# A change to a kernel

A Trainium2 kernel in raw Bass. Each change is traced through the code before it is run; then its result is given, and at the end why.

## The inputs

From the reference program:

~~~python
D_MODEL = 1024
BATCH = 1
SEQ = 256
DEPTH = 2
CHUNK = 64
Q_BLOCK = 128
MLA_HEADS = 8
MLA_NOPE = 64
MLA_ROPE = 32
MLA_V = 64
Q_LORA = 384
KV_LORA = 256
ROPE_THETA = 10000.0
SB_HEADS = 8
SB_DIM = 64
C_HEADS = 16
C_DIM = 64
LEFT_CHUNKS = 8
BAND = (LEFT_CHUNKS + 1) * CHUNK
REL_CLIP = 256
D_FF = -(-8 * D_MODEL // (3 * 256)) * 256
EVEN_IN = Q_LORA + KV_LORA + MLA_ROPE + 3 * SB_HEADS * SB_DIM
MIX_EVEN = MLA_HEADS * MLA_V + SB_HEADS * SB_DIM
MIX_ODD = C_HEADS * C_DIM
N_EVEN = (DEPTH + 1) // 2
N_ODD = DEPTH // 2
RMS_EPS = 1e-6
N_META = 16
HEAD_DIM = 64
A_Q_HEADS = D_MODEL // HEAD_DIM
A_KV_HEADS = A_Q_HEADS // 4
IDX_HEADS = 8
IDX_DIM = 64
B_HEADS = D_MODEL // HEAD_DIM
D_FF_2 = 4 * D_MODEL
BLOCK = 128
TOPK_MAX = 256
EPS = 1e-6
N_A = DEPTH // 2
N_B = DEPTH - N_A
A_Q_W = A_Q_HEADS * HEAD_DIM
A_KV_W = A_KV_HEADS * HEAD_DIM
IDX_Q_W = IDX_HEADS * IDX_DIM
A_IN_W = A_SPLITS[-1] + IDX_HEADS
B_W = B_HEADS * HEAD_DIM
KV_IN_W = 2 * B_W + B_HEADS
def setup_inputs(seed=0):
    out = dict(first_inputs(seed))
    for name, value in second_inputs(seed + 1).items():
        if name != "x":
            out[name + "_2"] = value
    return out
def setup_inputs(seed=0):
    import zlib
    import numpy as np
    out = dict(_drawn_inputs(seed))
    spreads = {}
    factors = {'ev_g_cq': 3.222,
     'ev_g_ckv': 2.731,
     'a_q_gain_2': 8.0,
     'a_k_gain_2': 8.0,
     'kv_norm_2': 8.0,
     'kv_k_gain_2': 8.0,
     'b_q_gain_2': 8.0}
    for name, (base, spread) in spreads.items():
        noise = np.random.default_rng([zlib.crc32(name.encode()), seed]).standard_normal(out[name].shape)
        drawn = base * np.exp(spread * noise) if base else spread * noise
        out[name] = __import__('jax').numpy.asarray(drawn.astype(out[name].dtype))
    for name, factor in factors.items():
        out[name] = (out[name] * factor).astype(out[name].dtype)
    return out
~~~

## The kernel

This version passes the check below. Parts that the changes do not touch are left out, as marked.

~~~python
import math
from contextlib import ExitStack
import concourse.bass as bass
import numpy as np
from concourse import mybir
ALU = mybir.AluOpType
ACT = mybir.ActivationFunctionType
AX = mybir.AxisListType
F32 = mybir.dt.float32
F32R = mybir.dt.float32r
BF16 = mybir.dt.bfloat16
P = 128
D = 1024
DC = D // P
META = 16
SEQ = 256
T = META + SEQ
# ... lines 18 to 21 left out
HD = 64
# ... lines 23 to 28 left out
NEG = -1e30
# ... lines 30 to 55 left out
MIX_AT = {u: START["mix"] + j for j, u in enumerate(MIX)}
# ... lines 57 to 61 left out
DSA = [("ki", 0)] + [("qi", j) for j in range(4)] + [("dk", j) for j in range(2)] + [("dv", j) for j in range(2)] + [
    ("dq", j) for j in range(8)]
GAINS = ["mix0", "ffn0", "mix1", "ffn1", "final", "attn0", "mlp0", "kvn", "attn1", "mlp1"]
GCOL = {name: DC * i for i, name in enumerate(GAINS)}
GCOL.update(cq=80, ckv=83, aq=85, ak=86, kk=87, bq=88, fb=89, aqt=90)
NG = 91
CONSTS = [("ident", 128), ("headones", 128), ("laterneg", 128), ("allneg", 128),
          ("rotm", 128), ("before", 256), ("causal", 128), ("cos", T), ("sin", T),
          ("cosm", SEQ), ("sinm", SEQ), ("latemask", 384), ("rep", 128), ("tailsel", 8)]
# ... lines 71 to 94 left out
        self.sem, self.done, self.it, self.per, self.here = sem, 0, None, 0, 0
# ... lines 96 to 107 left out
def program(nc, stream, xT, metaT, gains, consts, relh, decay, out):
    with ExitStack() as ctx:
        def sb(name, cols, dt=F32):
            return ctx.enter_context(nc.sbuf_tensor(name, [P, cols], dt))
        def sem(name):
            return ctx.enter_context(nc.semaphore(name))
# ... lines 114 to 130 left out
        bias = sb("bias_columns", 3)
# ... lines 132 to 136 left out
        wi = sb("wi", 30)
# ... lines 138 to 149 left out
        x2_t = area(V0 + T, 3 * T).rearrange("p (b t) -> p b t", b=3)
# ... lines 151 to 170 left out
        hqt = area(K0 + 2 * T, 16)
        tailrow = area(K0 + 2 * T + 16, 8)
# ... lines 173 to 188 left out
        def const(name):
            a, b = CCOL[name]
            return c_t[:, a:b]
# ... lines 192 to 203 left out
        bank = [ctx.enter_context(nc.psum_tensor(f"bank{i}", [P, 512], F32)) for i in range(8)]
# ... lines 205 to 218 left out
        late_meta = sem("late_meta")
        y_sq, y_stat, y_rstd, y_norm, y_cos, y_sin, y_turned, y_done = sems(
            "y_sq y_stat y_rstd y_norm y_cos y_sin y_turned y_done")
        y_swapped = sems("y_swapped0 y_swapped1 y_swapped2 y_swapped3")
        s_ready, s_max, p_exp, p_norm, pt_ready, pt_copied, o_ready, o_hi, o_lo = sems(
            "s_ready s_max p_exp p_norm pt_ready pt_copied o_ready o_hi o_lo")
        z_ready, z_log, z_split, z_masked, z_sum, z_arg, z_exp, z_w, z_o, z_ohi, z_olo = sems(
            "z_ready z_log z_split z_masked z_sum z_arg z_exp z_w z_o z_ohi z_olo")
        c_ready, c_stored, c_masked, meta_copied = sems("c_ready c_stored c_masked meta_copied")
        c_loaded = sems("c_loaded0 c_loaded1")
        rel_loaded = sems("rel_loaded0 rel_loaded1")
        lat_hi, lat_lo, lat_sq, lat_stat, lat_rstd, kr_rot, kr_done = sems(
            "lat_hi lat_lo lat_sq lat_stat lat_rstd kr_rot kr_done")
        m_cos, m_sin, m_qdone, m_turned, m_vstored, m_kdone = sems(
            "m_cos m_sin m_qdone m_turned m_vstored m_kdone")
# ... lines 234 to 239 stand in the diff
            "t_q t_gather t_s t_row t_max t_exp t_p t_pt t_pts t_o t_ohi t_olo")
        dve_chain, act_chain = sems("dve_chain act_chain")
        FIRST, WHOLE = slice(META, T), slice(0, T)
        def width(cols):
            return cols.stop - cols.start
        def split_hi(act, n, w=UNIT):
            s = n.mod(RING)
            act.wait_ge(w_loaded[s], (n.div(RING) + 1).times(16).value())
            if (n + (1 - RING)).c > 0:
                act.wait_ge(w_used, (n + (1 - RING)).value())
            act.activation(whi[:, s, 0:w], raw[:, s, 0:w], ACT.Copy).then_inc(w_hi, 1)
        def split_lo(dve, n, w=UNIT):
            s = n.mod(RING)
            dve.wait_ge(w_hi, (n + 1).value())
            dve.tensor_tensor(wlo[:, s, 0:w], raw[:, s, 0:w], whi[:, s, 0:w].bitcast(F32),
                              ALU.subtract).then_inc(w_lo, 1)
        def unit_mm(pe, n, dst, xhi, xlo, cols, chunks=DC, at=0, first=True, last=True, x=None, used=True, inside=None):
            s = n.mod(RING)
            pe.wait_ge(w_lo, (n + 1).value())
            for i in range(chunks):
# ... lines 260 to 268 left out
                mm = pe.matmul(dst, lo, a, start=False, stop=last and i == chunks - 1)
            if used:
                mm.then_inc(w_used, 1)
        def chunks_mm(pe, n, dst, xhi, xlo, cols, chunks, ready, first, last, used):
            s = n % RING
            pe.wait_ge(w_lo, n + 1)
            for i in chunks:
# ... lines 276 to 280 left out
                mm = pe.matmul(dst, lo, a, start=False, stop=last and i == chunks[-1])
            if used:
                mm.then_inc(w_used, 1)
# ... lines 284 to 286 left out
        def meta_act(act, m):
# ... lines 288 to 290 left out
            act.activation(uhi[:, m, 0:META], x, ACT.Copy, scale=gain("attn0", m)).then_inc(meta_hi, 1)
# ... lines 292 to 299 left out
        def norm_act(act, k, m, cols, name):
# ... lines 301 to 306 left out
            act.activation(uhi[:, m, cols], h[:, m, cols], ACT.Copy, scale=u_gain(k, name, m)).then_inc(u_hi, 1)
# ... lines 308 to 310 left out
            if k == BETWEEN:
                act.activation(x2_sq[:, m, cols], h[:, m, cols], ACT.Square, scale=gain(name, m)).then_inc(x2_squares, 1)
# ... lines 313 to 348 left out
        def norm_rstd(act, link, k, cols):
# ... lines 350 to 352 left out
            act.activation(lg[:, cols], bank[STAT][:, 0:width(cols)], ACT.Ln, scale=1.0 / D, bias=bias[:, 0:1]).then_inc(link.sem, 1)
            act.wait_ge(link.sem, link.next())
            if k != BETWEEN:
                act.activation(rstd[:, 0, cols], lg[:, cols], ACT.Exp, scale=-0.5).then_inc(rstd_ready, 1)
                return
            act.activation(x2_t[:, 0, FIRST], lg[:, FIRST], ACT.Exp, scale=-1.0).then_inc(x2_factor, 1)
            act.activation(rstd[:, 1, FIRST], lg[:, FIRST], ACT.Exp, scale=-0.5).then_inc(x2_factor, 1)
            act.wait_ge(x2_mean, 2)
            act.activation(x2_t[:, 2, :], x2_t[:, 1, :], ACT.Ln, scale=1.0 / D, bias=bias[:, 0:1]).then_inc(x2_log, 1)
            act.wait_ge(x2_logs, 1)
            act.activation(rstd[:, 0, :], x2_t[:, 2, :], ACT.Exp, scale=-0.5).then_inc(rstd_ready, 1)
        def between_dve(dve):
# ... lines 365 to 369 left out
            dve.tensor_copy(x2_t[:, 1, 0:META], bank[5][:, 0:META]).then_inc(x2_mean, 1)
            dve.wait_ge(x2_factor, 1)
            dve.tensor_tensor(x2_t[:, 1, FIRST], bank[5][:, FIRST], x2_t[:, 0, FIRST], ALU.mult).then_inc(x2_mean, 1)
            dve.wait_ge(x2_log, 1)
            dve.tensor_tensor(x2_t[:, 2, FIRST], x2_t[:, 2, FIRST], lg[:, FIRST], ALU.add).then_inc(x2_logs, 1)
# ... lines 375 to 392 left out
        def resid_act(act, link, name, kc, cols, norm, gname, ahead=0):
# ... lines 394 to 435 left out
        def swiglu_act(act, link, name, cols):
            with act.Fori(0, FC1 // 2) as it:
                link.enter(it, 4)
                n0, b0 = At(START[name], it, 4), At(BSTART[name], it, 4)
                for j in range(2):
# ... lines 441 to 443 left out
                    act.activation(e, gate[:, j, cols], ACT.Exp, scale=-1.0).then_inc(link.sem, 1)
                    act.wait_ge(link.sem, link.next())
                    act.activation(e, e, ACT.Ln, bias=bias[:, 1:2]).then_inc(link.sem, 1)
                    act.wait_ge(link.sem, link.next())
                    act.activation(e, e, ACT.Exp, scale=-1.0).then_inc(e_ready, 1)
# ... lines 449 to 530 left out
        def proj_pe(pe, name, kind, cols, norm, sum_norm=None, meanwhile=(), done=0, end=True):
# ... lines 532 to 534 left out
            def body(g, k, it, trips):
                def turn(j):
# ... lines 537 to 542 left out
                    if ta is not None:
                        pe.transpose(dst[0:META, 256:384], vy[:, (j + VTURN[name]) % 4, ta:ta + META], const("ident"))
                    pe.transpose(dst[:, 0:128], vy[:, (j + VTURN[name]) % 4, t0:t0 + 128], const("ident"))
                    pe.transpose(dst[:, 128:256], vy[:, (j + VTURN[name]) % 4, t1:t1 + 128], const("ident")).then_inc(v_turned, 1)
                def stat(j):
# ... lines 548 to 551 left out
                    pe.matmul(bank[5 + j % 2][:, 0:n_cols], const("headones"), ysq[:, j % 2, cols],
# ... lines 553 to 576 left out
        def proj_act(act, link, name, kind, cols, between=None, end=True):
            n_cols = width(cols)
            def body(g, k, it, trips):
                def rms(j):
# ... lines 581 to 585 left out
                    act.activation(lg[:, cols], bank[5 + j % 2][:, 0:n_cols], ACT.Ln, scale=1.0 / HD, bias=bias[:, 0:1]).then_inc(link.sem, 1)
                    act.wait_ge(link.sem, link.next())
                    act.activation(hr[:, j % 2, cols], lg[:, cols], ACT.Exp, scale=-0.5).then_inc(y_rstd, 1)
# ... lines 589 to 613 left out
        def late_turn_pe(pe, name, j, b, y):
# ... lines 615 to 617 left out
            if ta is not None:
                pe.transpose(dst[0:META, 256:384], y[:, ta:ta + META], const("ident"))
            pe.transpose(dst[:, 0:128], y[:, t0:t0 + 128], const("ident"))
            pe.transpose(dst[:, 128:256], y[:, t1:t1 + 128], const("ident")).then_inc(v_turned, 1)
# ... lines 622 to 633 left out
        def proj_dve(dve, link, name, kind, cols, first=None, scale=1.0, gcol=None, norm=0, between=None):
# ... lines 635 to 637 left out
            def body(g, k, it, trips):
# ... lines 639 to 644 left out
                for j in range(k):
# ... lines 646 to 648 left out
                    if kind == "plain":
                        dve.scalar_tensor_tensor(out=chunk_at(first, g + j, cols), in0=src, scalar=scale, in1=rstd[:, 0, cols],
# ... lines 651 to 681 left out
        def turn_pe(pe, a, i):
# ... lines 683 to 686 left out
            idn = const("ident")
# ... lines 688 to 709 left out
        def scale_dve(dve, link, a, i):
# ... lines 711 to 713 left out
            for t, (c0, w) in enumerate(((0, a.w0), (a.w0, a.w1))):
# ... lines 715 to 750 left out
        def pair_scores_pe(pe, a, s):
# ... lines 752 to 755 left out
            for i in pair:
                pe.matmul(sc[i % 2][:, 0:a.w0], a.q(i)[:, 0:128], a.k(i)[:, 0:a.w0], start=True, stop=True,
                          skip_group_check=True)
            for i in pair:
                pe.matmul(sc[i % 2][:, a.w0:a.w0 + a.w1], a.q(i)[:, 128:256], a.k(i)[:, 0:a.w1], start=True, stop=True,
                          skip_group_check=True).then_inc(s_ready, 1)
        def pair_values_pe(pe, a, s):
# ... lines 763 to 767 left out
            if a.pre:
                pe.wait_ge(meta_copied, s + 1)
                for i in pair:
                    pe.matmul(dst[i % 2][:, 0:256], a.va(i), probTA[:, 256 * (i % 2):256 * (i % 2) + 256], start=True, stop=False,
                              skip_group_check=True)
            for i in pair:
                pe.matmul(dst[i % 2][:, 0:256], a.v(i, 0), a.pt[:, i % 2, 0:256], start=not a.pre, stop=False, skip_group_check=True)
            for i in pair:
                mm = pe.matmul(dst[i % 2][:, 128:256], a.v(i, 1), a.pt[:, i % 2, 256:384], start=False, stop=True,
                               skip_group_check=True)
            mm.then_inc(o_ready, 1)
# ... lines 779 to 781 left out
        def biased_max_dve(dve, a, i):
# ... lines 783 to 797 left out
            for t, (c0, w) in enumerate(((0, a.w0), (a.w0, a.w1))):
                more = score[t][:, 0:w] if a is dsa else add[:, c0:c0 + w]
                c = 4 * (i // 2) + 2 * t + i % 2
                dve.tensor_tensor_reduce(out=a.bufs[i % a.n][:, c0:c0 + w], in0=sc[:, c0:c0 + w], in1=more,
                                         scale=nhq[:, c:c + 1] if a is dsa else -1.0, scalar=-NEG, op0=ALU.add, op1=ALU.min,
                                         accum_out=a.nmx[:, i % a.n, t:t + 1]).then_inc(s_max, 1)
        def pair_biased_exp_act(act, a, s):
            for i in (2 * s, 2 * s + 1):
                act.wait_ge(s_max, 2 * (a.head0 + i + 1))
                for t, (c0, w) in enumerate(((0, a.w0), (a.w0, a.w1))):
                    p = a.bufs[i % a.n][:, c0:c0 + w]
                    act.activation(p, p, ACT.Exp, scale=-1.0, bias=a.nmx[:, i % a.n, t:t + 1],
# ... lines 810 to 829 left out
        def band_pe(pe):
# ... lines 831 to 835 left out
            def last_early_turn():
# ... lines 837 to 840 left out
                pe.transpose(dst[:, 0:128], yb[:, v % 4, META:META + 128], const("ident"))
                pe.transpose(dst[:, 128:256], yb[:, v % 4, META + 128:T], const("ident")).then_inc(v_turned, 1)
# ... lines 843 to 873 left out
            for j, c in enumerate((6, 7, 7)):
# ... lines 875 to 911 left out
        def band_dve(dve, link):
            a, n0, b0, last = band, START["bqk"], BSTART["bqk"], band.pairs - 1
            def unit(j, first, scale):
                dve.wait_ge(w_used, n0 + j + 1)
                dve.scalar_tensor_tensor(out=chunk_at(first, At(j // 2), FIRST), in0=bank[2 + (b0 + j) % 2][:, 0:SEQ], scalar=scale,
# ... lines 917 to 923 left out
            for s in range(a.pairs):
# ... lines 925 to 927 left out
                unit(2 * s, Q0, HD ** -0.5)
# ... lines 929 to 948 left out
        def fox_pe(pe):
# ... lines 950 to 967 left out
            def stat(j):
                cols = fox_cols(j)
                pe.wait_ge(y_sq, r0 + j + 1)
                pe.matmul(block_bank(fox_at(j))[:, 0:width(cols)], const("headones"), ysq[:, j % 2, cols],
                          start=True, stop=True).then_inc(y_stat, 1)
            def last_early_turn():
# ... lines 974 to 977 left out
                pe.transpose(bank[5][0:META, 256:384], y[:, 0:META], const("ident"))
                pe.transpose(bank[5][:, 0:128], y[:, META:META + 128], const("ident"))
                pe.transpose(bank[5][:, 128:256], y[:, META + 128:T], const("ident")).then_inc(v_turned, 1)
# ... lines 981 to 1018 left out
            for j, c in enumerate((6, 7, 7)):
# ... lines 1020 to 1022 left out
        def fox_act(act, link):
# ... lines 1024 to 1029 left out
            def rms(j):
# ... lines 1031 to 1035 left out
                act.activation(lg[:, cols], bank[2 + (b0 + fox_at(j)) % 2][:, 0:width(cols)], ACT.Ln, scale=1.0 / HD,
                               bias=bias[:, 0:1]).then_inc(link.sem, 1)
                act.wait_ge(link.sem, link.next())
                act.activation(hr[:, j % 2, cols], lg[:, cols], ACT.Exp, scale=-0.5).then_inc(y_rstd, 1)
# ... lines 1040 to 1147 left out
        def first_pe(pe):
# ... lines 1149 to 1156 left out
            for s, (a, k) in enumerate(((0, QC), (QC, KVC))):
                pe.wait_ge(lat_sq, a + k)
                for i in range(k):
                    mm = pe.matmul(bank[5 + s][:, 0:SEQ], ones[:, :], latsq[:, a + i, FIRST], start=i == 0, stop=i == k - 1)
                mm.then_inc(lat_stat, 1)
# ... lines 1162 to 1167 left out
        def mix_turn_pe(pe, p):
# ... lines 1169 to 1173 left out
            for t in range(2):
                for i in range(2):
                    c = 128 * t + 64 * i
                    mm = pe.transpose(bank[6][:, c:c + 64], mk[64:128, 2 * p + i, 128 * t:128 * t + 128],
                                      const("ident")[64:128, 64:128])
            mm.then_inc(m_turned, 1)
# ... lines 1180 to 1247 left out
        def first_act(act, link):
# ... lines 1249 to 1252 left out
            for m in range(DC):
# ... lines 1254 to 1259 left out
                act.activation(uhi[:, m, FIRST], h[:, m, FIRST], ACT.Copy, scale=gain("mix0", m)).then_inc(u_hi, 1)
# ... lines 1261 to 1268 left out
            for i in range(QC + KVC + 1):
                if i + AHEAD >= EARLY:
                    split_hi(act, At(i + AHEAD))
                if i < QC + KVC:
# ... lines 1273 to 1275 left out
                    act.activation(ahi[:, 16 + i, FIRST], lat[:, i, FIRST], ACT.Copy, scale=g).then_inc(lat_hi, 1)
            for s, w in enumerate((QL, KVL)):
# ... lines 1278 to 1281 left out
                act.activation(lg[:, FIRST], bank[5 + s][:, 0:SEQ], ACT.Ln, scale=1.0 / w, bias=bias[:, 0:1]).then_inc(link.sem, 1)
                act.wait_ge(link.sem, link.next())
                act.activation(rstd[:, 1 + s, FIRST], lg[:, FIRST], ACT.Exp, scale=-0.5).then_inc(lat_rstd, 1)
# ... lines 1285 to 1321 left out
        def first_dve(dve, link):
# ... lines 1323 to 1330 left out
            dve.tensor_scalar(gains8[:, 0:1], gain("aq"), HD ** -0.5, None, ALU.mult).then_inc(consts_cast, 1)
            dve.tensor_scalar(gains8[:, 1:2], gain("bq"), HD ** -0.5, None, ALU.mult).then_inc(consts_cast, 1)
            dve.tensor_scalar(gains8[:, 2:3], gain("aqt"), HD ** -0.5, None, ALU.mult).then_inc(consts_cast, 1)
# ... lines 1334 to 1348 left out
            dve.tensor_copy(rowsb[:, :], const("rep")).then_inc(consts_cast, 1)
# ... lines 1350 to 1358 left out
        def mix_dve(dve, link):
            def unit(kind, i):
# ... lines 1361 to 1369 left out
                else:
                    dst, scale = (sbq, HD ** -0.5) if kind == "q" else (sbk, 1.0)
                    dve.scalar_tensor_tensor(out=dst[:, i, FIRST], in0=src[:, 0:SEQ], scalar=scale, in1=rstd[:, 0, FIRST],
# ... lines 1373 to 1421 left out
        def stick_z_pe(pe, s):
# ... lines 1423 to 1429 left out
            for b in range(2):
                mm = pe.matmul(bank[2 + b][:, 256:384], k[b][:, 128:256], q[b][:, 128:256], start=True, stop=True)
            mm.then_inc(z_ready, 1)
        def stick_sums_pe(pe, s):
            pe.wait_ge(z_masked, 2 * (s + 1))
            pe.wait_ge(z_split, 4 * (s + 1))
            for b in range(2):
                dst, x = bank[2 + b], nlk[:, b, :]
                pe.matmul(dst[:, 0:256], const("laterneg"), x[:, 0:256], start=True, stop=False, skip_group_check=True)
                pe.matmul(dst[:, 128:256], const("allneg"), x[:, 256:384], start=False, stop=True, skip_group_check=True)
                mm = pe.matmul(dst[:, 256:384], const("laterneg"), x[:, 256:384], start=True, stop=True, skip_group_check=True)
            mm.then_inc(z_sum, 1)
        def stick_values_pe(pe, s):
            pe.wait_ge(z_w, 2 * (s + 1))
            for t, cols, w in ((0, slice(0, 256), slice(0, 256)), (1, slice(128, 256), slice(256, 384))):
                for b in range(2):
                    c = L0 + s * 256 + t * 128 + 64 * b
                    mm = pe.matmul(bank[2][64 * b:64 * b + 64, cols], scr[:, c:c + 64], zlog[:, b, w], start=t == 0, stop=t == 1,
                                   skip_group_check=True)
            mm.then_inc(z_o, 1)
        def stick_logs_act(act, link, s, b):
# ... lines 1451 to 1456 left out
            act.activation(z, z, ACT.Exp, scale=-1.0).then_inc(link.sem, 1)
            act.wait_ge(link.sem, link.next())
            act.activation(z, z, ACT.Ln, bias=bias[:, 1:2]).then_inc(z_log, 1)
        def stick_exp_act(act, s):
            for b in range(2):
                act.wait_ge(z_arg, 2 * s + b + 1)
                act.activation(zlog[:, b, :], ls[:, b, :], ACT.Exp).then_inc(z_exp, 1)
# ... lines 1464 to 1477 left out
            dve.tensor_tensor(x, x, const("before").rearrange("p (c n) -> p c n", n=P), ALU.mult).then_inc(z_masked, 1)
# ... lines 1479 to 1485 left out
                x = diagonals(zlog[:, b, :])
                dve.tensor_tensor(x, x, const("before").rearrange("p (c n) -> p c n", n=P), ALU.mult).then_inc(z_w, 1)
        def stick_out_dve(dve, s):
            dve.wait_ge(z_ohi, s + 1)
            dve.tensor_tensor(alo[:, 4 + s, FIRST], bank[2][:, 0:256], ahi[:, 4 + s, FIRST].bitcast(F32),
                              ALU.subtract).then_inc(z_olo, 1)
        ROPED = {"ki": 0, "qi": 1, "dk": 5, "dq": 7}
        def dsa_bank(i):
            return bank[(BSTART["ki"] + i) % 4 if i < 15 else i - 9]
        def dsa_slot(i):
            name, j = DSA[i]
            return yb[:, (3 + j if name == "dv" else ROPED[name] + j) % 4, :]
        def rms_of(i):
            name, j = DSA[i]
            return RFIRST[name] + j if name in RFIRST else None
# ... lines 1501 to 1506 stand in the diff
        def dsa_swap_sp(sp, i):
            name, j = DSA[i]
            o = rope_of(i)
            if name == "dk":
                sp.wait_ge(y_norm, rms_of(i) + 1)
                y = y2[:, rms_of(i) % 2, :]
            else:
                sp.wait_ge(evac, BSTART["ki"] + i + 1)
                y = dsa_slot(i)
            if o >= 4:
                sp.wait_ge(y_sin, o - 3)
            if name == "ki":
                sp.wait_ge(wi_scaled, 1)
                sp.dma_start(y[64:128, :], y[0:64, :]).then_inc(ki_copied, 16)
            for p in range(0, P, 32):
                q = (p ^ 32) % (64 if name == "ki" else P)
                sp.dma_start(yr[p:p + 32, o % 4, :], y[q:q + 32, :]).then_inc(y_swapped[o % 4], 16)
        def dsa_pe(pe):
            n0, b0 = START["ki"], BSTART["ki"]
            def unit(i):
                pe.wait_ge(evac, b0 + i - 3)
                if i >= 4:
                    name, j = DSA[i - 4]
                    if name in RFIRST:
                        pe.wait_ge(y_rstd, RFIRST[name] + j + 1)
# ... lines 1532 to 1538 stand in the diff
                if i == 0:
                    norm_pe(pe, BETWEEN, WHOLE)
            def first(i):
                name, j = DSA[i]
                if name == "dk":
                    pe.wait_ge(y_sq, rms_of(i) + 1)
                    pe.matmul(dsa_bank(i)[:, 0:T], const("headones"), ysq[:, rms_of(i) % 2, :], start=True, stop=True).then_inc(y_stat, 1)
# ... lines 1546 to 1554 stand in the diff
                    pe.wait_ge(evac, b0 + i + 1)
                    t0, t1, ta = VTILES["dv"]
                    y, out_v = dsa_slot(i), dsa_bank(i)
                    pe.transpose(out_v[0:META, 256:384], y[:, ta:ta + META], const("ident"))
                    pe.transpose(out_v[:, 0:128], y[:, t0:t0 + 128], const("ident"))
                    pe.transpose(out_v[:, 128:256], y[:, t1:t1 + 128], const("ident")).then_inc(v_turned, 1)
            def second(i):
                name, j = DSA[i]
                if name == "ki":
                    pe.wait_ge(wi_scaled, 1)
                    for t in range(3):
                        w = min(128, T - 128 * t)
# ... lines 1567 to 1575 stand in the diff
                if p > 0:
                    pe.wait_ge(ix_relu, 6 * p)
                q, k = ([half(q_all[:, c, :], i) for i in range(2)] for c in (p, 4))
                for i in range(2):
                    pe.matmul(bank[4 + i][:, 0:128], q[i][:, 0:128], k[i][:, 0:128], start=True, stop=True, skip_group_check=True)
                for i in range(2):
                    pe.matmul(bank[4 + i][:, 128:384], q[i][:, 128:256], k[i][:, 0:256], start=True, stop=True, skip_group_check=True)
                for i in range(2):
                    pe.matmul(bank[6 + i][0:META, 0:T], q[i][:, 256:T], k[i][:, 0:T], start=True, stop=True).then_inc(ix_ready, 1)
            a = dsa
            def scores(s):
                pe.wait_ge(y_turned, ROPED["dq"] + s + 1)
                if s == 0:
                    pe.wait_ge(y_rstd, RFIRST["dq"] + 5)
                pair_scores_pe(pe, a, s)
            for i in range(len(DSA)):
# ... lines 1592 to 1638 left out
                unit_mm(pe, At(START["out2"] + j), bank[OUT_BANKS["out2"][j]][:, 0:T], ahi, alo, WHOLE)
        def dsa_act(act, link):
            n0, b0 = START["ki"], BSTART["ki"]
            def square(i):
                r = rms_of(i)
                act.wait_ge(evac, b0 + i + 1)
                if r - 1 > 0:
                    act.wait_ge(y_stat, r - 1)
                act.activation(ysq[:, r % 2, :], dsa_slot(i), ACT.Square).then_inc(y_sq, 1)
            def rms(i):
                r = rms_of(i)
                act.wait_ge(y_stat, r + 1)
                if DSA[i][0] == "dq":
                    c, st = hq[:, DSA[i][1], :], dsa_bank(i)
                    j = DSA[i][1]
                    for t in range(2):
# ... lines 1655 to 1666 stand in the diff
                    act.wait_ge(y_norm, r - 1)
                if r > 0:
                    act.wait_ge(y_rstd, r)
                act.activation(lg[:, :], dsa_bank(i)[:, 0:T], ACT.Ln, scale=1.0 / HD, bias=bias[:, 0:1]).then_inc(link.sem, 1)
                act.wait_ge(link.sem, link.next())
                act.activation(hr[:, r % 2, :], lg[:, :], ACT.Exp, scale=-0.5).then_inc(y_rstd, 1)
            def store(i):
                j = DSA[i][1]
                act.wait_ge(v_turned, VFIRST["dv"] + j + 1)
                act.activation(v_cols(At(j), 256, 128, META), dsa_bank(i)[0:META, 256:384], ACT.Copy).then_inc(link.sem, 1)
                act.wait_ge(link.sem, link.next())
                act.activation(v_cols(At(j), 0, 256, P), dsa_bank(i)[:, 0:256], ACT.Copy).then_inc(v_stored, 1)
            def index(p):
                for i in (2 * p, 2 * p + 1):
                    act.wait_ge(ix_ready, i + 1)
                    if i == 0:
# ... lines 1683 to 1685 left out
                    act.activation(relu_t[64:P, i % 2, 0:128], bank[4 + i % 2][64:P, 0:128], ACT.Relu).then_inc(ix_relu, 1)
                    act.activation(relu[:, i % 2, 128:384], bank[4 + i % 2][:, 128:384], ACT.Relu).then_inc(ix_relu, 1)
                    act.activation(relu_t[0:META, i % 2, :], bank[6 + i % 2][0:META, 0:T], ACT.Relu).then_inc(ix_relu, 1)
            def query(i):
                name, j = DSA[i]
                r = rope_of(i)
                act.wait_ge(w_used, n0 + i + 1)
                if j == 0:
                    act.wait_ge(evac, b0 + i)
                if r == 4 or r >= 11:
                    swapped(act, r - 4)
                    act.wait_ge(y_cos, r - 3)
                if name == "dq" and j < 2:
                    act.wait_ge(v_turned, VFIRST["dv"] + j + 1)
                if name == "dq" and 2 <= j < 4:
# ... lines 1701 to 1709 stand in the diff
                    query(i)
# ... lines 1711 to 1717 stand in the diff
                    rms(i - 1)
                if i >= 1 and DSA[i - 1][0] == "dv":
                    store(i - 1)
                if 4 <= i < 8:
                    index(i - 4)
            a = dsa
            pair_biased_exp_act(act, a, 0)
            rms(len(DSA) - 2)
            rms(len(DSA) - 1)
            for s in range(1, 10):
                if s < 8:
                    pair_biased_exp_act(act, a, s)
                if s == 5:
                    tail_exp_act(act, 1)
                if s in (4, 8):
# ... lines 1733 to 1743 left out
        def dsa_dve(dve, link):
            n0, b0 = START["ki"], BSTART["ki"]
            def unit(i):
                name, j = DSA[i]
                dve.wait_ge(w_used, n0 + i + 1)
                src, r = dsa_bank(i)[:, 0:T], rope_of(i)
# ... lines 1750 to 1768 left out
                dve.wait_ge(y_rstd, rms_of(i) + 1)
                dve.tensor_scalar(nhq[:, 4 * j:4 * j + 4], hq[:, j, 0:4], -1.0, None, ALU.mult).then_inc(q_neg, 1)
            def rotated(i):
                o = rope_of(i)
                swapped(dve, o)
                dve.tensor_tensor(dsa_rope(i), yr[:, o % 4, :], sing if DSA[i][0] == "dq" else const("sin"), ALU.mult).then_inc(y_sin, 1)
            def second(i):
                if rope_of(i) is not None:
                    rotated(i)
                if DSA[i][0] == "dq":
                    negated(i)
            def weights(i):
                if DSA[i][0] == "ki":
                    dve.wait_ge(wi_turned, 2)
                    k = 8 ** -0.5 * HD ** -0.5
# ... lines 1784 to 1791 stand in the diff
                    w0, w1 = wi[:, i:i + 1], wi[:, 8 + i:9 + i]
                    if i == 0:
                        dve.tensor_scalar(score[0][64:P, 0:128], relu_t[64:P, 0, 0:128], w0[64:P], None, ALU.mult).then_inc(ix_acc, 1)
                        dve.tensor_scalar(score[0][0:META], relu_t[0:META, 0, :], w0[0:META], None, ALU.mult).then_inc(ix_acc, 1)
                        dve.tensor_scalar(score[1], relu[:, 0, 128:384], w1, None, ALU.mult).then_inc(ix_acc, 1)
                    else:
                        for t, src, w in ((0, relu_t[:, i % 2, :], w0), (1, relu[:, i % 2, 128:384], w1)):
                            dve.wait_ge(ix_acc, 2 * i + t if i > 1 else 2 + t)
                            dve.scalar_tensor_tensor(out=score[t], in0=src, scalar=w, in1=score[t], op0=ALU.mult,
                                                     op1=ALU.add).then_inc(ix_acc, 1)
            dve.wait_ge(rstd_ready, BETWEEN + 1)
            dve.wait_ge(x2_factor, 2)
            for i in range(len(DSA)):
                if 5 <= i < 9:
                    if i == 5:
# ... lines 1807 to 1859 left out
        def dsa_pool(pool):
# ... lines 1861 to 1870 left out
            for o, i in enumerate(units):
# ... lines 1872 to 1897 left out
        def topk_step(dve, link, t, n):
            sc = score[t]
            if n == 0:
                dve.wait_ge(ix_acc, 17)
                add_causal(dve, link, t)
            elif n < TOPK_STEPS - 1:
                dve.max(out=best, in_=sc).then_inc(link.sem, 1)
                dve.wait_ge(link.sem, link.next())
                dve.match_replace(out=sc, in_to_replace=best, in_values=sc, imm_value=TAKEN).then_inc(link.sem, 1)
                dve.wait_ge(link.sem, link.next())
            else:
                dve.tensor_scalar(sc, sc, TAKEN * 0.9, NEG, ALU.is_gt, ALU.mult).then_inc(link.sem, 1)
                dve.wait_ge(link.sem, link.next())
                add_causal(dve, link, t)
                if t == 1:
                    dve.tensor_copy(best, sc[:, 0:8]).then_inc(ix_mask, 1)
                if t == 0:
                    dve.tensor_copy(tailmask[0:META, :], sc[0:META]).then_inc(ix_mask, 1)
                    dve.wait_ge(ix_mask, 1)
                    dve.tensor_copy(sc[0:64, 0:128], const("causal")[0:64, :]).then_inc(ix_mask, 1)
        tprob = area(E0 + 664, T)
        tprobT = area(S0 + 4 * T, 384)
        def tail_scores_pe(pe, t):
            s = bank[1]
            pe.wait_ge(t_q, t + 1)
            pe.wait_ge(t_gather, t + 1)
            if t:
                pe.wait_ge(t_olo, t)
# ... lines 1926 to 1936 stand in the diff
            pe.wait_ge(t_p, t + 1)
            pe.transpose(pt[0:META, 256:384], tprob[:, 256:T], idn)
            pe.transpose(pt[:, 0:128], tprob[:, 0:128], idn)
            pe.transpose(pt[:, 128:256], tprob[:, 128:256], idn).then_inc(t_pt, 1)
        def tail_values_pe(pe, t):
            o = bank[1][:, 384:512]
            pe.wait_ge(t_pts, 2 * (t + 1))
            for tile, rows in ((0, P), (1, P), (2, META)):
                for b in range(2):
                    c = V0 + t * 384 + tile * 128 + 64 * b
                    mm = pe.matmul(o[64 * b:64 * b + 64, 0:64], scr[0:rows, c:c + 64],
                                   tprobT[0:rows, 128 * tile + 64 * b:128 * tile + 64 * b + 64],
                                   start=tile == 0, stop=tile == 2, skip_group_check=True)
            mm.then_inc(t_o, 1)
        def tail_exp_act(act, t):
            act.wait_ge(t_max, t + 1)
            if t > 0:
                act.wait_ge(t_pt, t)
            act.activation(tprob, bank[1][:, 0:T], ACT.Exp, bias=small[:, 60 + t:61 + t], scale=small[:, 22 + t:23 + t],
                           accum_out=small[:, 18 + t:19 + t]).then_inc(t_exp, 1)
        def tail_copy_act(act, t):
            pt = bank[1]
            act.wait_ge(t_pt, t + 1)
            if t > 0:
                act.wait_ge(t_o, t)
            act.activation(tprobT[0:META, 256:384], pt[0:META, 256:384], ACT.Copy).then_inc(t_pts, 1)
            act.activation(tprobT[:, 0:256], pt[:, 0:256], ACT.Copy).then_inc(t_pts, 1)
        def tail_out(t):
            return bank[1][:, 384:448].rearrange("p (c n) -> p c n", n=META)
        def tail_out_act(act, t):
            act.wait_ge(t_o, t + 1)
            act.activation(ahi[:, 4 * t:4 * t + 4, 256:T], tail_out(t), ACT.Copy).then_inc(t_ohi, 1)
        def tail_max_dve(dve, link, t):
            dve.wait_ge(t_s, t + 1)
            dve.tensor_tensor(tailrow, bank[1][:, 272:280], const("tailsel"), ALU.mult).then_inc(link.sem, 1)
            dve.tensor_reduce(small[:, 16 + t:17 + t], bank[1][:, 0:T], AX.X, ALU.max, negate=True).then_inc(t_row, 1)
            dve.wait_ge(link.sem, link.next())
            dve.tensor_reduce(small[:, 22 + t:23 + t], tailrow, AX.X, ALU.max).then_inc(t_row, 1)
            dve.wait_ge(t_row, 2 * t + 2)
            dve.tensor_tensor(small[:, 60 + t:61 + t], small[:, 16 + t:17 + t], small[:, 22 + t:23 + t], ALU.mult).then_inc(t_max, 1)
        def tail_norm_dve(dve, link, t):
            dve.wait_ge(t_exp, t + 1)
            dve.reciprocal(small[:, 20 + t:21 + t], small[:, 18 + t:19 + t]).then_inc(link.sem, 1)
            dve.wait_ge(link.sem, link.next())
            dve.tensor_scalar(tprob, tprob, small[:, 20 + t:21 + t], None, ALU.mult).then_inc(t_p, 1)
        def tail_lo_dve(dve, t):
            dve.wait_ge(t_ohi, t + 1)
            dve.tensor_tensor(alo[:, 4 * t:4 * t + 4, 256:T], tail_out(t),
                              ahi[:, 4 * t:4 * t + 4, 256:T].bitcast(F32), ALU.subtract).then_inc(t_olo, 1)
        fx, fe, fc = area(E0 + 1760, T), area(E0 + 1760 + T, T), area(S0 + 4 * T, T)
        fd = area(E0, 2 * T)
        def forget_pe(pe):
            n, b = START["ff"], BSTART["ff"]
# ... lines 1990 to 1992 left out
        def forget_act(act, link, j):
# ... lines 1994 to 2002 left out
            act.activation(e, e, ACT.Exp, scale=-1.0).then_inc(link.sem, 1)
            act.wait_ge(link.sem, link.next())
            act.activation(e, e, ACT.Ln, bias=bias[0:16, 1:2]).then_inc(f_log, 1)
# ... lines 2006 to 2027 left out
        def second_u_act(act, m):
            act.activation(ahi[:, 8 + m, :], h[:, m, :], ACT.Copy, scale=gain("attn1", m)).then_inc(u2_hi, 1)
# ... lines 2030 to 2044 left out
        def _(sp):
# ... lines 2046 to 2067 left out
            for j, (kind, i) in enumerate(MIX):
# ... lines 2069 to 2173 left out
        def _(pool):
            pool.memset(bias[:, 0:1], EPS).then_inc(bias_set, 1)
            pool.memset(bias[:, 1:2], 1.0).then_inc(bias_set, 1)
            pool.memset(bias[:, 2:3], math.log(EPS)).then_inc(bias_set, 1)
# ... lines 2178 to 2203 left out
def blocks_of(w, first, last):
    units = []
    for c in range(first, last, P):
        for r in range(0, w.shape[0], UNIT):
            units.append(unit_of(w[r:r + UNIT], np.arange(c, c + P)))
    return units
def stream_of(a):
    w_in = a["ev_w_in"][0]
    o = QL + KVL + ROPE
    nb = 8 * HD
    s = blocks_of(w_in, 0, QL) + blocks_of(w_in, QL, QL + KVL)
    kr = unit_of(w_in, np.arange(QL + KVL, o)).reshape(P, DC, P)
# ... lines 2216 to 2220 left out
    for kind, first in (("q", o), ("k", o + nb)):
        for i, unit in enumerate(blocks_of(w_in, first, first + nb)):
            mix[kind, i] = unit
    uq, ukv = a["ev_w_uq"][0], a["ev_w_ukv"][0]
    for i in range(8):
        u = np.zeros((P, DC, P), uq.dtype)
        u[:, :QC] = unit_of(uq, np.arange(96 * i, 96 * i + 96)).reshape(P, DC, P)[:, :QC]
        u[:, QC:QC + KVC] = unit_of(ukv, np.arange(128 * i, 128 * i + 128)).reshape(P, DC, P)[:, :KVC]
# ... lines 2229 to 2242 left out
    two = np.arange(HD)
    paired = np.concatenate([HD * h + two for c in range(2) for r in range(4) for h in (8 * c + r, 8 * c + 4 + r)])
    s.append(unit_of(w, np.concatenate([qi + two, np.arange(ki, ki + 8)])))
# ... lines 2246 to 2249 left out
    s.append(unit_of(w, np.arange(2 * D, 2 * D + 16)))
# ... lines 2251 to 2257 left out
def gains_of(a):
    g = np.zeros((P, NG), np.float32)
    def put(name, v):
        v = np.asarray(v)
        g[:, GCOL[name]:GCOL[name] + v.size // P] = v.reshape(-1, P).T
    for name, v in (("mix0", a["g_mix"][0]), ("ffn0", a["g_ffn"][0]), ("mix1", a["g_mix"][1]), ("ffn1", a["g_ffn"][1]),
                    ("final", a["g_final"]), ("attn0", a["attn_norm_2"][0]), ("mlp0", a["mlp_norm_2"][0]), ("kvn", a["kv_norm_2"]),
                    ("attn1", a["attn_norm_2"][1]), ("mlp1", a["mlp_norm_2"][1]), ("cq", a["ev_g_cq"][0]), ("ckv", a["ev_g_ckv"][0])):
        put(name, v)
    for name, v in (("aq", a["a_q_gain_2"][0]), ("ak", a["a_k_gain_2"][0]), ("kk", a["kv_k_gain_2"]), ("bq", a["b_q_gain_2"][0])):
        put(name, np.concatenate([v, v]))
    put("aqt", np.tile(np.roll(np.asarray(a["a_q_gain_2"][0]), HD // 2), 2))
    g[0:16, GCOL["fb"]] = a["kv_f_bias_2"]
    return g
def constants():
    c = np.zeros((P, NCONST), np.float32)
    def put(name, v):
        v = np.asarray(v, np.float32)
        c[:v.shape[0], CCOL[name][0]:CCOL[name][0] + v.shape[1]] = v
    i, j = np.arange(P)[:, None], np.arange(P)[None, :]
    put("ident", i == j)
    put("headones", i // HD == j // HD)
    put("laterneg", -(i > j).astype(np.float32))
    put("allneg", -np.ones((P, P)))
    put("before", np.tile(i < j, (1, 2)))
    put("causal", np.where(j > i, NEG, 0.0))
# ... lines 2284 to 2287 left out
        return r
    put("rotm", exchange(NOPE, ROPE))
    def tables(n, dim, inv):
        ang = np.arange(n, dtype=np.float32)[:, None] * inv[None, :]
        return np.cos(ang).T.astype(np.float32), np.sin(ang).T.astype(np.float32)
    e = np.arange(0, HD, 2, dtype=np.float32) / np.float32(HD)
    cos, sin = tables(T, HD, (np.float32(1.0) / (np.float32(10000.0) ** e)).astype(np.float32))
    put("cos", np.tile(cos, (4, 1)))
    sign = np.where(i % HD < HD // 2, -1.0, 1.0)
    put("sin", sign * np.tile(sin, (4, 1)))
    e = -np.arange(0, ROPE, 2, dtype=np.float32) / np.float32(ROPE)
    cos, sin = tables(SEQ, ROPE, (np.float32(10000.0) ** e).astype(np.float32))
    z = np.zeros((NOPE, SEQ), np.float32)
    put("cosm", np.concatenate([z, cos, cos]))
    put("sinm", np.concatenate([z, -sin, sin]))
    late = np.where((i < 64) & (j >= 64), NEG, 0.0)
# ... lines 2304 to 2310 stand in the diff
    q, k = np.arange(P)[:, None], np.arange(P)[None, :]
    near = np.where(k // 64 > q // 64, rb.shape[1], 256 + q - k)
    at = np.concatenate([near, 256 + P + q - k, near], axis=1)
    return np.ascontiguousarray(padded[:, at].reshape(8, 2, P, 3 * P).transpose(0, 2, 1, 3))
def kernel(**inputs):
    from concourse import bacc
    from concourse.bass_utils import run_bass_kernel_spmd
    a = {k: np.asarray(v) for k, v in inputs.items()}
    nc = bacc.Bacc("TRN2", target_bir_lowering=False, num_devices=1, dynamic_dma_scratch_size=1024)
    def chunked(x):
        return np.ascontiguousarray(x.T.reshape(DC, P, x.shape[0]).transpose(1, 0, 2))
    arrays = {
        "stream": stream_of(a), "xT": chunked(a["x"][0]), "metaT": chunked(a["meta_tokens_2"]),
        "gains": gains_of(a), "consts": constants(), "relh": bias_tiles(a["od_rel_bias"][0]),
    }
    aps = [nc.dram_tensor(n, v.shape, mybir.dt.from_np(v.dtype), kind="ExternalInput").ap() for n, v in arrays.items()]
# ... lines 2327 to 2332 left out
~~~

## The check

Each version is built for the chip and then run in the instruction-level simulator with its race detector on. The run must end, and the outputs must be finite and agree with the reference within bounds. A version can fail by a data race, a semaphore race, a deadlock, NaN or inf, wrong values, a read of memory that it has not written, or a refusal by the build. The simulator fills memory that was never written with NaN and refuses most reads of bytes that still belong to an earlier tile.

## Change 1, to the kernel above

~~~diff
--- before.py
+++ after.py
@@ -234,6 +234,7 @@
         m_swapped = sems("m_swapped0 m_swapped1")
         ki_copied, wi_scaled, wi_turned, wi_done, ix_ready, ix_relu, ix_acc, ix_mask, ix_clear = sems(
             "ki_copied wi_scaled wi_turned wi_done ix_ready ix_relu ix_acc ix_mask ix_clear")
+        t_rep = sem("t_rep")
         f_exp, f_log = sems("f_exp f_log")
         q_tables, q_neg, q_eps = sems("q_tables q_neg q_eps")
         t_q, t_gather, t_s, t_row, t_max, t_exp, t_p, t_pt, t_pts, t_o, t_ohi, t_olo = sems(
@@ -1501,6 +1502,7 @@
         def rope_of(i):
             name, j = DSA[i]
             return ROPED[name] + j if name in ROPED else None
+        TOKENS = (0, 128, T - 128)
         SWAPS = 4 * 16
         def swapped(eng, o):
             eng.wait_ge(y_swapped[o % 4], SWAPS * (o // 4 + 1))
@@ -1532,7 +1534,7 @@
                     elif name == "dv":
                         pe.wait_ge(v_stored, VFIRST["dv"] + j + 1)
                     elif name == "ki":
-                        pe.wait_ge(wi_done, 4)
+                        pe.wait_ge(wi_done, 3)
                 if i == 15:
                     pe.wait_ge(ix_relu, 24)
                 unit_mm(pe, At(n0 + i), dsa_bank(i)[:, 0:T], uhi, ulo, WHOLE, x=u_chunk(BETWEEN) if i == 0 else None)
@@ -1546,9 +1548,8 @@
                 if name == "dq":
                     pe.wait_ge(y_sq, rms_of(i) + 1)
                     sq, st = ysq[:, rms_of(i) % 2, :], dsa_bank(i)
-                    for t in range(3):
-                        w = min(128, T - 128 * t)
-                        mm = pe.matmul(st[0:w, 288 + 2 * t:290 + 2 * t], sq[:, 128 * t:128 * t + w], const("headones")[:, 0:128:64],
+                    for t, c in enumerate(TOKENS):
+                        mm = pe.matmul(st[:, 288 + 2 * t:290 + 2 * t], sq[:, c:c + 128], const("headones")[:, 0:128:64],
                                        start=True, stop=True, skip_group_check=True)
                     mm.then_inc(y_stat, 1)
                 if name == "dv":
@@ -1567,9 +1568,8 @@
                         mm = pe.transpose(dsa_bank(i)[0:w, 8 * t:8 * t + 8], ysq[64:72, 0, 128 * t:128 * t + w], const("ident")[64:72, 64:72])
                     mm.then_inc(wi_turned, 1)
                     pe.wait_ge(wi_turned, 1)
-                    for t in range(3):
-                        w = min(128, T - 128 * t)
-                        mm = pe.transpose(dsa_bank(i)[0:w, 24 + t:25 + t], x2_t[0:1, 2, 128 * t:128 * t + w], const("ident")[0:1, 0:1])
+                    for t, c in enumerate(TOKENS):
+                        mm = pe.transpose(dsa_bank(i)[:, 24 + t:25 + t], x2_t[0:1, 2, c:c + 128], const("ident")[0:1, 0:1])
                     mm.then_inc(wi_turned, 1)
             def index(p):
                 pe.wait_ge(y_turned, p + 2)
@@ -1655,12 +1655,12 @@
                         act.activation(c[:, 2 * t:2 * t + 2], st[:, 288 + 2 * t:290 + 2 * t], ACT.Ln, scale=1.0 / HD,
                                        bias=wi[:, 27 + t:28 + t]).then_inc(link.sem, 1)
                         act.wait_ge(link.sem, link.next())
-                    act.activation(hqt[0:META, 2 * j:2 * j + 2], st[0:META, 292:294], ACT.Ln, scale=1.0 / HD,
-                                   bias=wi[0:META, 29:30]).then_inc(link.sem, 1)
+                    act.activation(hqt[:, 2 * j:2 * j + 2], st[:, 292:294], ACT.Ln, scale=1.0 / HD,
+                                   bias=wi[:, 29:30]).then_inc(link.sem, 1)
                     act.wait_ge(link.sem, link.next())
                     act.activation(c, c, ACT.Exp, scale=-0.5).then_inc(y_rstd, 1)
                     if j % 4 == 3:
-                        x = hqt[0:META, 2 * j - 6:2 * j + 2]
+                        x = hqt[:, 2 * j - 6:2 * j + 2]
                         act.activation(x, x, ACT.Exp, scale=-0.5).then_inc(t_q, 1)
                     return
                 if r - 1 > 0:
@@ -1701,9 +1701,8 @@
                     act.wait_ge(y_norm, RFIRST["dk"] + j - 1)
                 act.activation(dsa_slot(i), dsa_bank(i)[:, 0:T], ACT.Copy).then_inc(evac, 1)
             def epsilons():
-                act.wait_ge(wi_done, 4)
-                act.activation(wi[:, 27:29], wi[:, 24:26], ACT.Exp, bias=bias[:, 2:3]).then_inc(q_eps, 1)
-                act.activation(wi[0:META, 29:30], wi[0:META, 26:27], ACT.Exp, bias=bias[0:META, 2:3]).then_inc(q_eps, 1)
+                act.wait_ge(wi_done, 3)
+                act.activation(wi[:, 27:30], wi[:, 24:27], ACT.Exp, bias=bias[:, 2:3]).then_inc(q_eps, 1)
             for i in range(len(DSA)):
                 split_hi(act, At(n0 + i + AHEAD))
                 if DSA[i][0] in ("qi", "dq"):
@@ -1711,7 +1710,7 @@
                 if i == 5:
                     epsilons()
                 if DSA[i][0] == "dq" and DSA[i][1] == 0:
-                    act.wait_ge(q_eps, 2)
+                    act.wait_ge(q_eps, 1)
                 if rms_of(i) is not None:
                     square(i)
                 if 1 <= i < len(DSA) - 1 and rms_of(i - 1) is not None:
@@ -1784,8 +1783,7 @@
                     dve.tensor_scalar(wi[:, 0:16], dsa_bank(i)[:, 0:16], k, None, ALU.mult).then_inc(wi_done, 1)
                     dve.wait_ge(wi_done, 1)
                     dve.tensor_scalar(wi[0:META, 0:8], dsa_bank(i)[0:META, 16:24], k, None, ALU.mult).then_inc(wi_done, 1)
-                    dve.tensor_copy(wi[:, 24:26], dsa_bank(i)[:, 24:26]).then_inc(wi_done, 1)
-                    dve.tensor_copy(wi[0:META, 26:27], dsa_bank(i)[0:META, 26:27]).then_inc(wi_done, 1)
+                    dve.tensor_copy(wi[:, 24:27], dsa_bank(i)[:, 24:27]).then_inc(wi_done, 1)
             def index(p):
                 for i in (2 * p, 2 * p + 1):
                     dve.wait_ge(ix_relu, 3 * (i + 1))
@@ -1926,11 +1924,13 @@
             else:
                 pe.wait_ge(y_rstd, RFIRST["dq"] + 4)
             pe.wait_ge(ix_mask, 1)
-            pe.matmul(s[:, 272:280], const("rep")[0:META, :], hqt[0:META, 8 * t:8 * t + 8], start=True, stop=True, skip_group_check=True)
+            pe.matmul(s[:, 272:280], const("rep")[96:P, :], hqt[96:P, 8 * t:8 * t + 8], start=True, stop=True,
+                      skip_group_check=True).then_inc(t_rep, 1)
             for b in range(2):
                 rows = slice(64 * b, 64 * b + 64)
                 pe.matmul(s[rows, 0:T], tailq[rows, 64 * t:64 * t + 64], k_all[rows, t, 0:T], start=True, stop=False,
                           skip_group_check=True)
+            pe.wait_ge(t_rep, t + 1)
             pe.matmul(s[:, 0:T], repb, tailmask[0:META, :], start=False, stop=True, skip_group_check=True).then_inc(t_s, 1)
         def tail_turn_pe(pe, t):
             pt, idn = bank[1], const("ident")
@@ -2304,7 +2304,7 @@
     put("latemask", np.concatenate([late, np.zeros((P, P)), late], axis=1))
     r = np.arange(P)[:, None]
     put("tailsel", np.arange(8)[None, :] == 2 * (r % 64 // META) + r // 64)
-    put("rep", (np.arange(P)[None, :] % META) == np.arange(META)[:, None])
+    put("rep", (j % META == i % META) & ((i < META) | (i >= P - META)))
     return c
 def bias_tiles(rb):
     padded = np.concatenate([rb, np.full((rb.shape[0], 1), NEG, rb.dtype)], axis=1)
~~~

### Trace

1. The hunks in order.
- A semaphore `t_rep` is added.
- `TOKENS = (0, 128, T - 128)` = (0, 128, 144) is added.
- PE's wait before the reuse of the `ki` bank goes from `wi_done` 4 to 3.
- The `dq` statistics matmuls write all 128 rows of columns 288:294, and the third tile covers tokens 144..271.
- The epsilon transposes write all rows of columns 24:27 of the `ki` bank.
- ACT's `hqt` Ln and Exp run on 128 rows instead of 16.
- `epsilons` becomes one activation, 24:27 to 27:30, and its waits become `wi_done` 3 and `q_eps` 1.
- Two DVE copies merge into one.
- The tail matmul contracts rows 96:128 of `rep` and `hqt`, increments `t_rep`, and a PE wait on it stands before the mask matmul.
- `rep` gains ones in rows 112..127 and becomes 128 rows tall.

2. Is the third tile in range? T = 272, so 144 + 128 = 272. `sq[:, 144:272]` lies inside `ysq`, which `square` fills from the whole `dsa_slot(i)`, and PE waits for `y_sq` at `rms_of(i) + 1`. `x2_t[0:1, 2, 144:272]` lies inside a T-wide row. That row is written whole by the Ln `x2_t[:, 2, :]` and again over FIRST by DVE's add, both before this phase through `x2_log` and `x2_logs`. No unwritten byte is read.

3. Is a [1,128] transpose into `dsa_bank(0)[:, 24 + t:25 + t]` legal? The input is one partition by 128 columns, the output 128 by 1 in fp32, the identity [0:1, 0:1]. The shape is the same as tiles 0 and 1 already had. Columns 24, 25 and 26 are disjoint, and the weight transposes in 0:24 are unchanged, so their third tile still lands in rows 0:16 of columns 16:24, as DVE's `wi[0:META, 0:8]` line expects.

4. `wi_done` is counted by hand. The scaled copy makes 1, the META scaled copy 2, and `wi[:, 24:27]` 3; nothing printed increments it further. PE at unit 4 waits 3, which comes after all DVE reads of the bank. `epsilons` at i = 5 waits 3. Could a remaining wait ask for 4? The body of DVE's loop under `if i == 5:` is left out. The weights it needs are complete at 2, but the actual number cannot be read from the printed text. No printed wait asks for 4.

5. Does the wait at PE unit 4 leave a cycle? DVE reaches 3 after `wi_turned` 2, which PE issues in `second` of unit 0. The DVE block lost one instruction and no wait, so the chain only shortens.

6. `q_eps`: one activation writes 27:30, and `wi` has 30 columns, so 29 is the last one. Sources 24:27 hold 128 written rows each. The bias `bias[:, 2:3]` is the full-height log(EPS). The wait of 1 at the first `dq` covers the only increment. In `rms` the bias `wi[:, 29:30]` is therefore written in all 128 rows, and row p of column 29 belongs to token 144 + p, matching the row of `st[:, 292:294]`.

7. `hqt` in time, for j = 0, 3 and 7. j = 0 writes columns 0:2 and waits on its link. j = 3 writes 6:8, waits, and Exp runs over 0:8, incrementing `t_q` to 1. j = 7 writes 14:16, and Exp over 8:16 brings `t_q` to 2. The tail reads 8t:8t+8 after `t_q` t+1, so all 128 rows of the read columns are finished. Does anything else live in rows 16..127 of those columns? `hqt` spans K0+2T to +16, and `tailrow` starts at +16, so the two do not overlap. Earlier tenants of K0 are not printed here, but the same columns were already overwritten in rows 0:16 at this moment.

8. Values. Row i of `hqt` in 112..127 is token 144 + i = 256 + (i − 112). `rep[i, m]` is 1 where m % 16 = i % 16 = i − 112, so output row m receives token 256 + m % 16, as before. Rows 96..111 hold tokens 240..255, finite, and meet zero rows of `rep`: 96 ≤ i < 112 fails both `i < META` and `i >= P - META`. No NaN times zero arises. In `constants`, `i` and `j` are still the (P,1) and (1,P) grids; only `r` and `e` are rebound among printed lines. Rows 0..15 keep their old values, which the mask matmul's 16-row contraction needs. `rowsb` copies the whole constant; its further uses are left out.

9. Is the operand at 96 legal? The Trainium skill's TensorE page allows row tile starts at 0/32/64/96, and 32 rows from 96 end at 128. The two operands start on the same partition, both in SBUF, and M = 128 columns land in bank 1, columns 272:280. Whether the builder adds a narrower rule for 96 is not shown.

10. Does moving to row tile 96 create a bank conflict? Order on PE: rep (rows 96..127, output all quadrants of bank 1), b = 0 (rows 0..63, output 0..63), b = 1 (rows 64..127, output 64..127), mask (rows 0..15, all quadrants). The PSUM page warns that different row tiles writing one bank × quadrant can collide. Rep against b = 0 is now a pair of different row tiles, though not of one tiling mode (32 rows by 128 columns against 64 by 64): quadrants 0 and 1, disjoint columns 272:280 and 0:272, with no wait between them. Previously rep shared row group 0 with b = 0. The `t_rep` wait stands after b = 1, so it does not separate this pair.

11. How would the check see that pair? The printed kernel already has b = 1 (row tile 64) followed by the mask matmul (row tile 0) in quadrants 2 and 3 of bank 1, with no wait and on overlapping bytes, and that version passed. That does not make the chip safe, but it shows that this same-bank pair of row tiles was not refused. Rep and b = 0 have no byte in common. The suspicion remains as a chip hazard with modest weight for this check.

12. Can DVE read rep's columns too early? `t_s` is incremented by the mask matmul, which PE issues only after `t_rep` reaches t + 1, so 272:280 is complete when `tail_max_dve` reads it. For t = 0 the value is 1 and for t = 1 it is 2, each from the matmul just above, so the PE cannot block itself.

13. Flags: rep's `start=True` clears the bits of bank 1. b = 0 and b = 1 then clear their own quadrants and overwrite 0:T, and the mask adds. Matmuls complete in program order by the TensorE page, so rep cannot clear after b = 0. Data in 272:280 is not erased by a bit clear. In the `dq` banks three independent `start=True` matmuls never accumulate, so the taller third one harms nothing.

14. Weighing. Counts, rows, tokens and constants agree. What remains is the row-tile pair of step 10, an unseen `wi_done` or `q_eps` wait, and a builder rule on partition 96. The riskiest new access is the read `hqt[96:P, ...]` with its output in bank 1; the read is closed by `pe.wait_ge(t_q, t + 1)` before, the output for t = 1 by `pe.wait_ge(t_olo, t)`, and `pe.wait_ge(t_rep, t + 1)` holds the mask matmul after. The expected outcome is a pass, with a bank conflict as the nearest alternative.

Verdict before the run: it passes the check (chance of passing: 71 in 100).

### Result

The version passed the check. It also gave the right result on a Trainium2 chip.

## Why change 1 passed

A near version failed with a data race:

~~~text
PsumBankConflict: PSUM bank conflict (core 0): Activation READ(bank6) and the earlier PE WRITE(bank6) both use PSUM bank 6, partitions 0-31, and nothing orders them: the earlier instruction is PE instruction #5435 and engine Activation is only synchronized with PE instructions through #5427.
Prior Instruction I-4824 :  PE Matmult wait:S[ix_mask]>=1 out=[dt.float32@bank6_set+384:[[512, 128], [1, 8]]] in=[dt.float32@scratch_set+1174688:[[12208, 32], [1, 8]], dt.float32@constants_set+252064:[[2600, 32], [1, 128]]] start_tensor_calc=True stop_tensor_calc=True tile_size=(32, 128) tile_position=(96, 0) 
[cut]
~~~

From that version to this one:

~~~diff
--- before.py
+++ after.py
@@ -235,4 +235,5 @@
         ki_copied, wi_scaled, wi_turned, wi_done, ix_ready, ix_relu, ix_acc, ix_mask, ix_clear = sems(
             "ki_copied wi_scaled wi_turned wi_done ix_ready ix_relu ix_acc ix_mask ix_clear")
+        t_rep = sem("t_rep")
         f_exp, f_log = sems("f_exp f_log")
         q_tables, q_neg, q_eps = sems("q_tables q_neg q_eps")
@@ -1915,6 +1916,4 @@
         tprob = area(E0 + 664, T)
         tprobT = area(S0 + 4 * T, 384)
-        def tail_factors(t):
-            return bank[6][:, 384 + 8 * t:392 + 8 * t]
         def tail_scores_pe(pe, t):
             s = bank[1]
@@ -1926,9 +1925,11 @@
                 pe.wait_ge(y_rstd, RFIRST["dq"] + 4)
             pe.wait_ge(ix_mask, 1)
-            pe.matmul(tail_factors(t), const("rep")[96:P, :], hqt[96:P, 8 * t:8 * t + 8], start=True, stop=True, skip_group_check=True)
+            pe.matmul(s[:, 272:280], const("rep")[96:P, :], hqt[96:P, 8 * t:8 * t + 8], start=True, stop=True,
+                      skip_group_check=True).then_inc(t_rep, 1)
             for b in range(2):
                 rows = slice(64 * b, 64 * b + 64)
                 pe.matmul(s[rows, 0:T], tailq[rows, 64 * t:64 * t + 64], k_all[rows, t, 0:T], start=True, stop=False,
                           skip_group_check=True)
+            pe.wait_ge(t_rep, t + 1)
             pe.matmul(s[:, 0:T], repb, tailmask[0:META, :], start=False, stop=True, skip_group_check=True).then_inc(t_s, 1)
         def tail_turn_pe(pe, t):
@@ -1968,5 +1969,5 @@
         def tail_max_dve(dve, link, t):
             dve.wait_ge(t_s, t + 1)
-            dve.tensor_tensor(tailrow, tail_factors(t), const("tailsel"), ALU.mult).then_inc(link.sem, 1)
+            dve.tensor_tensor(tailrow, bank[1][:, 272:280], const("tailsel"), ALU.mult).then_inc(link.sem, 1)
             dve.tensor_reduce(small[:, 16 + t:17 + t], bank[1][:, 0:T], AX.X, ALU.max, negate=True).then_inc(t_row, 1)
             dve.wait_ge(link.sem, link.next())
~~~

The riskiest point is where the 32-row `rep` product lands. It is written to `s[:, 272:280]` with `s = bank[1]`, beside the tail scores. DVE reads it only after `dve.wait_ge(t_s, t + 1)`, and `t_s` is raised by the mask matmul, the last of the group. ACT's first printed read of that group waits for `t_max`. For t = 1 PE also waits `t_olo`; for t = 0, the case in the message above (`+384`), it waits for `y_rstd` at `RFIRST["dq"] + 4`.

The near version put the product in `bank[6][:, 384 + 8 * t:392 + 8 * t]`. Its message names that matmul (`bank6_set+384`, `tile_position=(96, 0)`) and an ACT read of bank 6 synchronized only through PE #5427, before #5435. The reader's line is cut; likely it is `rms(15)`, since `dsa_bank(15)` is `bank[6]`. Distinct columns do not help: the message goes by bank and partitions, and the PSUM page guards by bank and quadrant.

Rows 96:128 also make the product and the mask matmul different 32-row tiles writing bank 1. The PSUM page leaves that ordering to software; `pe.wait_ge(t_rep, t + 1)` supplies it. Removing that wait was not run. Values hold because row i of 112..127 carries token 144 + i, and `rep` is zero in rows 96..111.

The trace in hindsight. Step 12 is right that `t_s` orders the DVE read after the whole bank-1 group, but the near version kept that wait too; what differs is the bank, and no step lists ACT's uses of it. Step 9 is false in "M = 128 columns land in bank 1, columns 272:280": 8 columns land, on 128 partitions. Step 8 is false in "only `r` and `e` are rebound": `e`, `cos` and `sin` are rebound; `r`, `i` and `j` are not, so its conclusion stands. Step 2's "both before this phase" is not supported by the printed code: `dsa_pe` itself issues `norm_pe(pe, BETWEEN, WHOLE)` in unit 0, and `dsa_dve` waits for the `rstd_ready` that follows `x2_logs`; the pass shows that no unwritten byte was read.

Step 10 never says that `t_rep` separates the product from the mask matmul, the same-mode row-tile pair. Its doubt about `b = 0` has no ordering line, but the two differ in tiling mode (32 by 128 against 64 by 64), and the PSUM page's measured collision is between row tiles of one tiling mode; this chip run was right. Step 4 rested on left-out lines; the pass settles the unseen `wi_done` wait for this check. Step 9's doubt about partition 96 is settled by the build.

To carry over. When a small matmul result is moved to spare PSUM columns or another row tile, list every other engine's use of that whole bank and quadrant and find the wait ordering each. Also find the wait or explicit drain between different row tiles of one tiling mode writing that bank and quadrant.
